# A change to a kernel

A Trainium2 kernel in raw Bass. Each change is traced through the code before it is run; then its result is given, and at the end why.

## The inputs

From the reference program:

~~~python
D_MODEL = 1024
BATCH = 1
SEQ = 512
DEPTH = 1
N_MOD = 6
GLA_HEADS = 4
GLA_DK = D_MODEL // 2
GLA_DV = D_MODEL
GLA_HEAD_K = GLA_DK // GLA_HEADS
GLA_HEAD_V = GLA_DV // GLA_HEADS
GLA_LOWRANK = 16
GLA_TAU = 16.0
GLA_CHUNK = 64
DIL_PATTERNS = ((128, 1), (512, 4), (2048, 16))
DIL_GROUPS = len(DIL_PATTERNS)
DIL_HEADS_PER_GROUP = 8
DIL_HEAD_DIM = 64
DIL_HEADS = DIL_GROUPS * DIL_HEADS_PER_GROUP
DIL_WIDTH = DIL_HEADS * DIL_HEAD_DIM
DIL_OUT = DIL_HEADS_PER_GROUP * DIL_HEAD_DIM
DIL_BLOCK = 128
REL_BUCKETS = 32
REL_MAX_DIST = 2048
IN_SPLITS = (GLA_DK, GLA_DK, GLA_DV, GLA_DV, GLA_LOWRANK, DIL_WIDTH, DIL_WIDTH, DIL_WIDTH, D_MODEL, D_MODEL)
IN_COLS = sum(IN_SPLITS)
MOE_GROUPS = 4
MOE_EXPERTS = 8
MOE_TOPK = 2
MOE_FF = D_MODEL // 2
LN_EPS = 1e-5
kernel_name = "hybrid_gla_dilated_attn_hmoe_deepnorm"
~~~

The reference program's inputs, by name, type and shape:

~~~text
x: float32 [1, 512, 1024]
c: float32 [1, 1024]
rel_bias: float32 [32, 24]
w_ada: float32 [1, 1024, 6144]
b_ada: float32 [1, 6144]
w_in: float32 [1, 1024, 9744]
w_gla_gate: float32 [1, 16, 512]
b_gla_gate: float32 [1, 512]
gla_norm: float32 [1, 1024]
w_proj_gla: float32 [1, 1024, 1024]
w_proj_attn: float32 [1, 512, 1024]
w_out: float32 [1, 1024, 1024]
ln1_g: float32 [1, 1024]
ln1_b: float32 [1, 1024]
w_router_group: float32 [1, 1024, 4]
b_router_group: float32 [1, 4]
w_router_expert: float32 [1, 1024, 32]
b_router_expert: float32 [1, 32]
w_exp_gate: float32 [1, 4, 8, 1024, 512]
w_exp_up: float32 [1, 4, 8, 1024, 512]
w_exp_down: float32 [1, 4, 8, 512, 1024]
ln2_g: float32 [1, 1024]
ln2_b: float32 [1, 1024]
~~~

## The kernel

This version passes the check below. Parts that the changes do not touch are left out, as marked.

~~~python
import concourse.bass as bass
from concourse import mybir
from contextlib import ExitStack
import math
import numpy as np
P = 128
D = 1024
S = 512
KD = D // P
NT = S // P
N_MOD = 6
GH, GDK, GDV = 4, 128, 256
CHUNK, SUB = 64, 16
NCH, NSUB = S // CHUNK, CHUNK // SUB
LOWRANK, TAU = 16, 16.0
GROUPS, HPG, DH = 3, 8, 64
# ... lines 17 to 32 left out
LRA = 3072
# ... lines 34 to 39 left out
NCONST = I32 + 32
IOTA = NCONST
NALL = NCONST + P
JB = (384, 256, 256)
JOFF = (0, 384, 640)
NJ = 896
def shape_constants():
# ... lines 47 to 55 left out
    c[:, E128:E128 + 32] = C * np.arange(32)
    c[:, J8:J8 + 8] = np.arange(8)
    c[:, EVEN:EVEN + 4] = 2 * np.arange(4)
    c[:, ROWREL:ROWREL + 8] = p + P * np.arange(8) - EMPTY_ROW
    c[:, IOTA:IOTA + P] = np.arange(P)
    c[:, I32:I32 + 32] = np.arange(32)
    return c
def t5_bucket(dist):
    exact = BUCKETS // 2
    d = np.maximum(dist, 1).astype(np.float32)
    big = exact + (np.log(d / np.float32(exact)) / np.float32(math.log(MAX_DIST / exact))
                   * np.float32(BUCKETS - exact)).astype(np.int32)
    return np.where(dist < exact, dist, np.minimum(big, BUCKETS - 1))
def bias_selectors():
    sel = np.zeros((BUCKETS + 1, NJ), np.float32)
    for g, (first, last, unit, every) in enumerate(((255, 128, 1, 1), (127, 127, 4, 1), (127, 127, 4, 4))):
        for j in range(JB[g]):
            m = first - j
            if 0 <= m <= last and m % every == 0:
                sel[t5_bucket(np.array(m * unit)), JOFF[g] + j] = 1.0
# ... lines 76 to 82 stand in the diff
    ctx = ExitStack()
    BASE = 16512
    def at(name, kb, shape, dt=f32):
        return nc.alloc_sbuf_tensor_at(name, shape, dt, offset=BASE + int(kb * 1024))
    def sem(name):
        return ctx.enter_context(nc.semaphore(name))
    def dram(name, shape, dt=f32):
        return nc.dram_tensor(name, shape, dt, kind="Internal").ap()
    uT = at("uT", 0, [P, KD, S])
    mT = at("mT", 0, [P, KD, S])
    ring = [at(f"ring{i}", 16 + 16 * i, [P, 8, 512]) for i in range(2)]
    qaT = at("qaT", 48, [P, GH, S])
    kaT = at("kaT", 56, [P, GH, S])
# ... lines 96 to 105 stand in the diff
    kg = [at(f"kg{i}", 104 + 24 * i, [P, 4, S]) for i in range(2)]
    vg = [at(f"vg{i}", 112 + 24 * i, [P, NT, 512]) for i in range(2)]
    x1 = at("x1", 96, [P, NT, D])
    mods = at("mods", 120, [P, 3, D])
    mod_g2 = at("mod_g2", 193.5, [P, D])
# ... lines 111 to 117 stand in the diff
    t2 = at("t2", 146, [P, S])
    t3 = at("t3", 148, [P, S])
    Bc = at("Bc", 150, [P, S])
    KI = at("KI", 152, [P, NCH, NSUB, CHUNK])
    St = at("St", 160, [P, NCH, GDV])
    gn_b = at("gn_b", 160, [P, D])
# ... lines 124 to 132 left out
    bias = at("bias", 189.5, [P, HPG, 256])
# ... lines 134 to 149 left out
    w_hi = [at(f"w_hi{n}", kb, [P, 2048], r32) for n, kb in enumerate(HI_AT)]
    FD = FF // P
    xg = [at(f"xg{i}", 144 + 4 * i, [P, D]) for i in range(2)]
    xT_hi = [at(f"xT_hi{i}", 152 + 8 * i, [P, KD, C], r32) for i in range(2)]
    xT_lo = [at(f"xT_lo{i}", 156 + 8 * i, [P, KD, C], r32) for i in range(2)]
# ... lines 155 to 158 left out
    yb = [at(f"yb{i}", 178 + 4 * i, [P, D]) for i in range(2)]
    ya = [at(f"ya{i}", 64 + 4 * i, [P, D]) for i in range(2)]
    yc = [at(f"yc{i}", 72 + 4 * i, [P, D]) for i in range(2)]
    r2 = [at(f"r2{i}", 80 + 4 * i, [P, D]) for i in range(2)]
    ln2gb = at("ln2gb", 88, [P, 2, D])
    cst = at("cst", 197.5, [P, NCONST])
    lraT = at("lraT", 202, [LOWRANK, S])
    wgg = at("wgg", 204, [LOWRANK, 512])
    rt_mask = at("rt_mask", 186, [P, 2, NT, NE])
    rt = at("rt", 187, [P, 10, NT, NE])
    rt_w = at("rt_w", 192, [P, 64])
# ... lines 170 to 176 stand in the diff
    bgl = sm[:, 16:20]
    Dl = sm[:, 20:28]
    ssq, rstd = sm[:, 28:32], sm[:, 32:36]
# ... lines 180 to 194 left out
    ident = cst[:, IDENT:IDENT + P]
    ones = cst[:, ONES:ONES + P]
    ps = ctx.enter_context(nc.psum_tensor("ps", [P, 8, 512], f32))
    def bank(i):
        return ps[:, i, :]
# ... lines 200 to 202 left out
    u2_d = dram("u2_d", [NROWS, D])
    x1_d = dram("x1_d", [S, D])
    y_d = dram("y_d", [NROWS, D])
    def cols(w, c0, n=512):
        return w[:, c0:c0 + n].rearrange("(k p) n -> p k n", p=P)
    items = []
    def ada(b):
# ... lines 210 to 217 stand in the diff
        zblk("qd", QD + 512 * g), zblk("kd", KDL + 512 * g), zblk("vd", VD + 512 * g)
    def wide(name, src, c0=0):
        items.append(("pe", src, (name, c0)))
    zblk("ga", GA), zblk("ga", GA + 512)
    ada(4), zblk("gd", GD)
    ada(5), zblk("gd", GD + 512)
    ada(6), wide("pg", cols(w_pg, 0), 0)
    ada(7), ada(10), ada(11), wide("pg", cols(w_pg, 512), 512)
    ada(8), wide("pa", w_pa.rearrange("(k p) n -> p k n", p=P))
    ada(9), wide("wo", cols(w_out, 0), 0)
    wide("wo", cols(w_out, 512), 512)
    slot, rank, before = {}, {}, {}
    first_gate = [n for n, it in enumerate(items) if it[2][0] == "ga"][0]
# ... lines 231 to 238 left out
    for n, it in enumerate(items):
        if it[0] == "dve":
# ... lines 241 to 248 stand in the diff
    def sum_all(b):
        steps.append(("sum", (b, 0, KD)))
# ... lines 251 to 253 left out
    for n, it in enumerate(items):
# ... lines 255 to 258 left out
    for o in sum(gla_q, []):
        z(o)
    g0 = sum(att_q[0:3], [])
    for h in range(GH):
        z(("gp", h, None))
        steps.append(("gla_args", h))
        z(g0[3 * h]), z(g0[3 * h + 1])
        steps.append(("gla_kt", h))
        steps.append(("gla_kv", h))
# ... lines 268 to 312 left out
    for ct in range(KD):
        z(("pg", ct, pgn[ct // 4]))
        steps.extend(between[ct])
    for t in range(4):
        z(("yattT", t, None))
    for ct in range(KD):
        z(("pa", ct, pan))
        if 1 <= ct <= 4:
            steps.append(("sum", (9, 2 * ct - 2, 2 * ct)))
    steps.append(("ada", 9))
    after_wo = {4: [("u2T", 0)], 5: [("lg", 0)], 6: [("u2T", 1)], 7: [("lg", 1), ("u2T", 2), ("lg", 2)]}
    for j in range(2 * NT):
        z(("wo", j, won[j % 2]))
        steps.extend(after_wo.get(j, []))
    steps.extend([("u2T", 3), ("lg", 3)])
    LAST = {}
    for i, o in enumerate(outs):
# ... lines 330 to 332 left out
    def freed(i):
        e = outs[i][0] in DVE_OUT
# ... lines 335 to 345 stand in the diff
    relb_one = sem("relb_one")
    gla_abs, gla_ln, gla_arg, gla_exp, gla_fac = sem("gla_abs"), sem("gla_ln"), sem("gla_arg"), sem("gla_exp"), sem("gla_fac")
    kt_ps, kt_sb, kv_ps, at_ps, st_sb, at_sb, o_ps, ssq_rdy, y_rdy = (sem(n) for n in (
        "kt_ps", "kt_sb", "kv_ps", "gatt_ps", "state_sb", "gatt_sb", "gla_o_ps", "ssq_rdy", "gla_y"))
    s_ps, s_sb, p_sb, pt_ps, pt_sb, pv_ps, og_rdy = (sem(n) for n in (
        "s_ps", "s_sb", "p_sb", "pt_ps", "pt_sb", "pv_ps", "og_rdy"))
    att_st = [sem("att_store0"), sem("att_store1")]
    att_ld, cm_m, cm_e, yatt_rdy, x1_in = sem("att_load"), sem("cm_max"), sem("cm_exp"), sem("yatt_rdy"), sem("x1_in")
    res_rdy, ln_in, u2_rdy, u2_st, u2T_ps, u2T_sb, lg_ps = (sem(n) for n in (
        "res_rdy", "ln_in", "u2_rdy", "u2_store", "u2T_ps", "u2T_sb", "logits_ps"))
    rt_ge, rt_gexp, rt_asg, rk_ps, oh_rdy, zero_rdy, ids_ps, idx_rdy, tab_rdy, x1_rdy = (sem(n) for n in (
        "rt_gargs", "rt_gexp", "rt_assign", "rank_ps", "onehot_rdy", "zero_rdy", "ids_ps", "idx_rdy", "tab_rdy", "x1_rdy"))
    w_in_sb = [sem(f"w_piece_in{n}") for n in range(NRAW)]
    w_hi_rdy, w_lo_rdy, w_used = sem("w_hi_rdy"), sem("w_lo_rdy"), sem("w_used")
    x1_st, x1_back, x_hi, h_hi = (sem(n) for n in ("x1_store", "x1_back", "moe_x_hi", "moe_h_hi"))
    xg_in = [sem("xg_in0"), sem("xg_in1")]
    pool_seen = sem("pool_seen")
    idxc_rdy, idxs_rdy, m_xt, m_xT, m_sig, m_gs, m_h, m_hps, m_hT, m_ya = (sem(n) for n in (
        "idxc_rdy", "idxs_rdy", "moe_xt_ps", "moe_xT_sb", "moe_sig", "moe_gs", "moe_h",
        "moe_ht_ps", "moe_hT_sb", "moe_y_sb"))
    y_st = [sem("y_store0"), sem("y_store1")]
    fin_in = [sem("fin_in0"), sem("fin_in1")]
    fin_use, fin_rdy, ln2_in = sem("fin_used"), sem("fin_rdy"), sem("ln2_in")
    out_st = [sem("out_store0"), sem("out_store1")]
    dve_own, act_own, pool_own = sem("dve_own"), sem("act_own"), sem("pool_own")
    own = {"dve": 0, "act": 0, "pool": 0}
    def kv_bank(c):
        half = GDV * (c // 2 % 2)
# ... lines 374 to 377 left out
    def freed_wait(pe, i):
        if i >= 2:
            e, v = freed(i - 2)
            pe.wait_ge(out_dve if e else out_act, v)
# ... lines 382 to 387 left out
    def token_tile(k, g, t):
        if g == 0:
            return uT[:, k, P * t:P * t + P]
        return uT[:, k, :].rearrange("p (l r) -> p r l", r=4)[:, t, :]
# ... lines 392 to 394 left out
    def last_pair(eng, before=0):
        return eng.value_load(tab_u[0:1, NCHUNK + 1 + before:NCHUNK + 2 + before], min_val=NE // 2 - 1 - before,
                              max_val=(NE + MAX_EXTRA) // 2 - 1 - before)
# ... lines 398 to 409 stand in the diff
                if items[m][0] == "dve":
                    sp.wait_ge(ring_dve, dve_rank[m] + 1)
                else:
                    sp.wait_ge(out_rdy, LAST[m] + 1)
# ... lines 414 to 417 left out
            if kind == "ada":
                b = items[n][2][1]
                r = ada_pos[b]
                if r >= 2:
                    sp.wait_ge(bpad_use, r - 1)
                if b == 4:
# ... lines 424 to 430 stand in the diff
                if slot[n] == AUX1:
                    for h in range(2):
                        sp.dma_start(aux1[h][:, :, :], items[n][1][:, KD // 2 * h:KD // 2 * h + KD // 2, :]).then_inc(ring_in[AUX1], 16)
                    return
            sp.dma_start(dst, items[n][1]).then_inc(ring_in[slot[n]], 16)
        n_items = len(items)
# ... lines 437 to 444 stand in the diff
            sp.dma_start(w_raw[n % NRAW][:, :], src[:, 2048 * h:2048 * h + 2048]).then_inc(w_in_sb[n % NRAW], 16)
        sp.wait_ge(out_dve, freed(max(j for j, o in enumerate(outs) if o[0] == "pa"))[1])
# ... lines 447 to 453 stand in the diff
            piece(4 + h, w_gate, 1, h)
        sp.wait_ge(out_dve, freed(max(j for j, o in enumerate(outs) if o[0] == "wo"))[1])
        for h in range(2):
            piece(6 + h, w_up, 1, h)
        sp.wait_ge(u2T_ps, 2 * NT)
        sp.wait_ge(u2_st, 32 * NT)
        for h in range(2):
            piece(8 + h, w_down, 0, h)
        sp.wait_ge(lg_ps, NT)
        for h in range(2):
            piece(10 + h, w_gate, 2, h)
        def stage(i, s, w_next=True):
            c = 2 * i + s
            e, e1, e0 = (sp.value_load(tab_u[0:1, bass.ds(x, 1)], min_val=0, max_val=NE - 1) for x in (c, c + 1, c - 1))
            todo = [(w_up, e), (w_down, e0)] + ([(w_gate, e1)] if w_next else [(w_down, e)])
            for j, (w, x) in enumerate(todo):
                for h in range(2):
                    n = 6 * s + 2 * j + h
                    sp.wait_ge(w_used, NRAW * i + n + 1)
                    piece(n, w, x, h)
        sp.wait_ge(tab_rdy, 1)
        last = last_pair(sp)
        with sp.Fori(1, last) as i:
# ... lines 477 to 479 left out
        stage(last, 1, w_next=False)
    @block.gpsimd
    def _(pool):
        def link(ins):
# ... lines 484 to 499 stand in the diff
        pool.wait_ge(brep_in, 16 * GROUPS)
        def load_bias(g):
# ... lines 502 to 506 left out
            src = bass.AP(brep_d[g].tensor, P - 1, [[HPG * JB[g] - 1, P], [JB[g], HPG], [1, n]])
            pool.dma_start(bias[:, :, 0:n], src).then_inc(bias_in, 16)
# ... lines 509 to 515 left out
        link(pool.memset(bpad[0][:, :], 0.0))
        link(pool.memset(bpad[1][:, :], 0.0))
        pool.sem_inc(zero_rdy, 1)
# ... lines 519 to 525 left out
        pool.wait_ge(ring_dve, ada_pos[10] + 1)
        pool.dma_start(x1[:, :, :], x.rearrange("(t p) d -> p t d", p=P)).then_inc(x1_in, 16)
        pool.wait_ge(yatt_rdy, 1)
        pool.wait_ge(out_rdy, [i for i, o in enumerate(outs) if o[0] == "yattT"][-1] + 1)
        pool.dma_start(ln_g[:, :], ln1_g.broadcast_to([P, D])).then_inc(ln_in, 16)
        pool.dma_start(ln_b[:, :], ln1_b.broadcast_to([P, D])).then_inc(ln_in, 16)
        pool.wait_ge(out_rdy, [i for i, o in enumerate(outs) if o[0] == "pa"][-1] + 1)
        pool.dma_start(wr_sb[:, :, :], w_router.rearrange("(k p) n -> p k n", p=P)).then_inc(ln_in, 16)
        pool.wait_ge(ada_out, ada_pos[11] + 1)
        pool.tensor_copy(mod_g2[:, :], mod_g2a[:, :]).then_inc(g2_kept, 1)
# ... lines 536 to 545 left out
        def gather(c, s):
            if not isinstance(c, int) or c >= 2:
                pool.wait_ge(m_xt, c - 1)
                pool.sem_inc(pool_seen, 1)
            rows = idx_u[:, c:c + 1] if isinstance(c, int) else idxc[s]
            if not isinstance(c, int):
                pool.tensor_copy(idxc[s], idx_u[:, bass.ds(c, 1)]).then_inc(idxc_rdy, 1)
                pool.wait_ge(idxc_rdy, c - 3)
                pool.sem_inc(pool_seen, 1)
            pool.indirect_dma_start(xg[s][:, :], None, u2_d, bass.IndirectOffsetOnAxis(ap=rows, axis=0),
                                    bounds_check=NROWS - 1, oob_is_err=False).then_inc(xg_in[s], 16)
        def scatter(c, s):
            pool.wait_ge(m_ya, 2 * c + 4)
            pool.sem_inc(pool_seen, 1)
            pool.tensor_copy(idxs[s], idx_u[:, bass.ds(c, 1)]).then_inc(idxs_rdy, 1)
            pool.wait_ge(idxs_rdy, c + 1)
            pool.sem_inc(pool_seen, 1)
# ... lines 563 to 569 left out
        last = last_pair(pool)
# ... lines 571 to 578 left out
        for s in range(2):
            pool.wait_ge(y_st[s], 16 * last + 16)
            pool.sem_inc(pool_seen, 1)
# ... lines 582 to 588 left out
    def _(pe):
        def tile_product(dst, lhs, rhs, n, done=None):
            for k in range(n):
                last = pe.matmul(dst, lhs(k), rhs(k), start=(k == 0), stop=(k == n - 1))
            if done is not None:
                last.then_inc(done, 1)
            return last
        pe.wait_ge(relb_one, 1)
        pe.wait_ge(bsel_in, 32)
        for g in range(GROUPS):
            dst = bank(2)[0:HPG, 0:JB[0]] if g == 0 else bank(3)[0:HPG, JOFF[g] - JOFF[1]:JOFF[g] - JOFF[1] + JB[g]]
# ... lines 600 to 606 stand in the diff
            freed_wait(pe, i)
            if n is not None:
# ... lines 609 to 619 stand in the diff
            elif kind == "yattT":
                pe.wait_ge(yatt_rdy, 1)
                yv = yatt[:, :, :, :].rearrange("p t h e -> p t (h e)")
                for t in range(NT):
# ... lines 624 to 631 stand in the diff
            elif kind in ("qa", "ka", "qd", "kd", "ga", "gd"):
                last = tile_product(dst, lambda k: w[:, k, qc], lambda k: uT[:, k, :], KD)
            elif kind in ("va", "ra"):
                last = tile_product(dst, lambda k: uT[:, k, qc], lambda k: w[:, k, :], KD)
            elif kind == "vd":
                g = group_of(n)
                last = tile_product(dst, lambda k: token_tile(k, g, q), lambda k: w[:, k, :], KD)
            elif kind == "pg":
                if q == 0:
                    pe.wait_ge(out_act, freed(max(j for j, o in enumerate(outs) if o[0] == "yT"))[1])
                qq = slice(P * (q % 4), P * (q % 4) + P)
                last = tile_product(dst, lambda k: w[:, k, qq], lambda k: yglaT[:, k, :], KD)
            elif kind == "pa":
                if q == 0:
                    pe.wait_ge(out_act, freed(max(j for j, o in enumerate(outs) if o[0] == "yattT"))[1])
                wv = w[:, :, :].rearrange("p (k a) n -> p k (a n)", a=2)
                last = tile_product(dst, lambda k: wv[:, k, qc], lambda k: yattT[:, k, :], 4)
            else:
                t = q // 2
                if q == 0:
                    pe.wait_ge(out_dve, freed(max(j for j, o in enumerate(outs) if o[0] == "pa"))[1])
                last = tile_product(dst, lambda k: mT[:, k, P * t:P * t + P], lambda k: w[:, k, :], KD)
            last.then_inc(out_rdy, 1)
        for kind, a in steps:
            if kind == "ada":
# ... lines 657 to 660 left out
                if r >= 1:
                    pe.wait_ge(ada_out, r)
                pe.matmul(bank(7), ones, acc[r % 2][:, :], start=True, stop=True).then_inc(ada_ps, 1)
# ... lines 664 to 672 left out
            elif kind == "gla_kv":
                if a == 0:
                    pe.wait_ge(bvec_rdy, 1)
                    pe.wait_ge(out_act, freed(max(j for j, o in enumerate(outs) if o[0] == "va"))[1])
# ... lines 677 to 702 left out
            elif kind == "S":
# ... lines 704 to 708 left out
                if j == 0:
                    last_v = max(i for i, o in enumerate(outs) if o[0] == "vd" and group_of(o[2]) == g)
                    pe.wait_ge(out_act, freed(last_v)[1])
# ... lines 712 to 746 left out
            elif kind == "lg":
                pe.wait_ge(u2T_sb, 2 * a + 2)
                pe.wait_ge(ln_in, 48)
                last = tile_product(bank(4)[:, 64 * a:64 * a + EG + NE], lambda k: u2T[:, k, P * a:P * a + P],
                                    lambda k: wr_sb[:, k, :], KD)
                last.then_inc(lg_ps, 1)
            elif kind == "PV":
# ... lines 754 to 760 left out
                for t in range(NT):
# ... lines 762 to 764 left out
                    m = 2 * t + 1 if g == 0 else t
                    last = pe.matmul(dst, PT[a % 2][:, m, :], v[:, t, DH * j:DH * j + DH],
# ... lines 767 to 773 stand in the diff
        for t in range(NT - 1):
            last = pe.matmul(bank(5)[:, NE * (t + 1):NE * NT].rearrange("p (t n) -> p t n", n=NE), ones,
# ... lines 776 to 783 left out
        def x_transposes(c, s, loads):
            pe.wait_ge(xg_in[s], 16 * loads)
            wait(pe, m_xT, c)
            for k in range(KD):
                last = pe.transpose(ps[:, 2 + k // 4, P * (k % 4):P * (k % 4) + P], xg[s][:, P * k:P * k + P], ident)
# ... lines 789 to 831 left out
        pe.sem_inc(w_used, NRAW)
# ... lines 833 to 837 left out
        last = last_pair(pe)
# ... lines 839 to 842 left out
        stage(last, 1, final=True)
    @block.scalar
    def _(act):
        def link(ins):
# ... lines 847 to 858 stand in the diff
            if kind in DVE_OUT and kind != "ra":
                return
            act.wait_ge(out_rdy, i + 1)
            if kind == "ra":
                m = sum(o[0] == "ra" for o in outs[:i])
                if m == 0:
                    act.wait_ge(bvec_out, 16)
                if m:
# ... lines 867 to 875 stand in the diff
            elif kind == "lra":
                last = act.copy(lraT[:, :], src[0:LOWRANK, :])
            elif kind == "qa":
                last = act.mul(qaT[:, q, :], src, GDK ** -0.5)
            elif kind == "ka":
                last = act.copy(kaT[:, q, :], src)
            elif kind == "va":
                c0 = items[n][2][1] - VA
                last = act.copy(va[:, q, c0:c0 + 512], src)
            elif kind in ("qd", "kd", "vd"):
# ... lines 886 to 888 left out
                if kind == "vd":
                    last = act.copy(vg[g % 2][:, q, :], src)
                else:
                    dst = (qg if kind == "qd" else kg)[g % 2][:, q, :]
                    last = act.copy(perm_out(dst, g), perm_in(src, g))
# ... lines 894 to 896 left out
            last.then_inc(out_act, 1)
        for kind, a in steps:
            if kind == "z":
                evac(a)
            elif kind == "gla_args":
                act.wait_ge(gla_abs, a + 1)
                link(act.activation(t2[:, :], t2[:, :], ACT.Exp, scale=-1.0))
                act.activation(t2[:, :], t2[:, :], ACT.Ln, bias=1.0).then_inc(gla_ln, 1)
# ... lines 905 to 910 left out
                act.activation(ki, ki, ACT.Exp, scale=1.0 / TAU).then_inc(gla_exp, 1)
            elif kind == "gla_o":
# ... lines 913 to 916 left out
                act.sem_inc(ssq_rdy, 1)
            elif kind == "S":
# ... lines 919 to 925 left out
                for t in range(NT):
                    w0, w1 = (0 if g == 0 and t else P if g == 0 else 0), (256 if g == 0 else P)
                    last = act.activation(Pr[a % 2][:, t, w0:w1], Ssb[a % 2][:, t, w0:w1], ACT.Exp,
                                          bias=nmx[a % 2][:, t:t + 1], accum_out=og[:, t, j, DH + 1:DH + 2])
                last.then_inc(p_sb, 1)
            elif kind == "PV":
# ... lines 932 to 935 left out
                act.sem_inc(og_rdy, 1)
# ... lines 937 to 951 left out
        def w_split(n, i):
# ... lines 953 to 956 left out
            act.copy(w_hi[n % NHI][:, :], w_raw[j][:, :]).then_inc(w_hi_rdy, 1)
# ... lines 958 to 961 left out
        def y_out(c, s, stored, pieces_after=10):
            act.wait_ge(w_used, 6 * c + (pieces_after + NRAW))
            wait(act, y_st[s], 16 * stored)
            act.copy(yb[s][:, 0:512], bank(5)).then_inc(m_ya, 1)
            act.copy(yb[s][:, 512:D], bank(6)).then_inc(m_ya, 1)
        def h_split(c):
            act.wait_ge(m_hps, c + 1)
            act.copy(hT_hi[:, :, :], bank(4).rearrange("p (f c) -> p f c", c=C)).then_inc(h_hi, 1)
# ... lines 970 to 988 left out
        act.sem_inc(m_ya, 2)
# ... lines 990 to 1007 left out
        last = last_pair(act)
# ... lines 1009 to 1011 left out
        stage(last, 0, last_pair(act, before=1))
        stage(last, 1, last, final=True)
        y_out(2 * last + 1, 1, last, pieces_after=6)
        act.dma_start(ln2gb[:, 0, :], ln2_g.broadcast_to([P, D])).then_inc(ln2_in, 16)
        act.dma_start(ln2gb[:, 1, :], ln2_b.broadcast_to([P, D])).then_inc(ln2_in, 16)
# ... lines 1017 to 1022 left out
    def _(dve):
        def link(ins):
            own["dve"] += 1
            ins.then_inc(dve_own, 1)
            dve.wait_ge(dve_own, own["dve"])
# ... lines 1028 to 1041 left out
        def ada_sum_up(b, k0, k1):
            n, r = ada_item[b], ada_pos[b]
            a = acc[r % 2]
            if k0 == 0:
                dve.wait_ge(ring_in[slot[n]], 32 if slot[n] == AUX1 else 16 * (rank[n] + 1))
                dve.wait_ge(bpad_in[r % 2], 16 * (r // 2 + 1))
                if r >= 2:
                    dve.wait_ge(ada_ps, r - 1)
            for k in range(k0, k1):
                ins = dve.scalar_tensor_tensor(out=a[:, :], in0=ada_rows(b, k), scalar=csil[:, k:k + 1],
                                               in1=(bpad[r % 2] if k == 0 else a)[:, :], op0=ALU.mult, op1=ALU.add)
                if k == 0:
                    ins.then_inc(bpad_use, 1)
                    dve.wait_ge(bpad_use, r + 1)
                elif k < KD - 1:
                    link(ins)
                else:
                    ins.then_inc(ada_sum, 1)
                    dve.wait_ge(ada_sum, r + 1)
            if k1 == KD:
                dve.sem_inc(ring_dve, 1)
# ... lines 1063 to 1069 stand in the diff
            kind, q, n = outs[i]
            src = bank(i % 2)
            if kind not in DVE_OUT or kind == "gp":
# ... lines 1073 to 1075 left out
            if kind == "ra":
                m = sum(o[0] == "ra" for o in outs[:i])
# ... lines 1078 to 1082 left out
                link(dve.tensor_tensor(d, src, sig_t[:, :], ALU.mult))
                link(dve.tensor_tensor(d, d, gn_b[:, c0:c0 + 512], ALU.mult))
                dve.sem_inc(out_dve, 1)
            elif kind == "pg":
                if q == 0:
                    dve.wait_ge(out_act, freed(max(j for j, o in enumerate(outs) if o[0] == "gd"))[1])
                dve.tensor_tensor(mT[:, q, :], src, sga[:, q, :], ALU.mult).then_inc(out_dve, 1)
            elif kind == "pa":
                link(dve.tensor_tensor(sgd[:, q, :], src, sgd[:, q, :], ALU.mult))
                link(dve.tensor_tensor(mT[:, q, :], mT[:, q, :], sgd[:, q, :], ALU.add))
                dve.sem_inc(out_dve, 1)
            else:
                t, half = q // 2, q % 2
# ... lines 1096 to 1102 stand in the diff
                    link(dve.tensor_tensor(mods[:, 2, :], ln_g[:, :], mods[:, 2, :], ALU.mult))
                    dve.wait_ge(out_rdy, i + 1)
                link(dve.tensor_tensor(lnt[0][:, hs], src, mods[:, 0, hs], ALU.mult))
                link(dve.scalar_tensor_tensor(out=x1[:, t, hs], in0=x1[:, t, hs], scalar=ALPHA, in1=lnt[0][:, hs],
                                              op0=ALU.mult, op1=ALU.add))
                dve.sem_inc(out_dve, 1)
                if half:
                    norm_rows(x1[:, t, :])
                    scale_rows(u2[:, t, :], x1[:, t, :], mods[:, 2, :], mods[:, 1, :]).then_inc(u2_rdy, 1)
# ... lines 1112 to 1122 left out
            link(dve.tensor_scalar(bnag[:, 1:2], bnag[:, 1:2], EPS, None, ALU.add))
            rsqrt(lrs, bnag[:, 1:2], rs_t[:, 0:1])
            link(dve.tensor_scalar(v, v, bnag[:, 0:1], lrs, ALU.subtract, ALU.mult))
# ... lines 1126 to 1145 stand in the diff
                gp = [i for i, o in enumerate(outs) if o[0] == "gp" and o[1] == a][0]
                dve.wait_ge(out_rdy, gp + 1)
                if a == 0:
                    dve.wait_ge(bvec_out, 16)
                    dve.wait_ge(out_act, freed(max(j for j, o in enumerate(outs) if o[0] == "ka"))[1])
# ... lines 1151 to 1153 left out
                dve.sem_inc(out_dve, 1)
# ... lines 1155 to 1159 left out
                link(dve.tensor_tensor_scan(Bc[:, :], cst[:, RESET:RESET + S], t1[:, :], 0.0, ALU.mult, ALU.add))
# ... lines 1161 to 1177 left out
            elif kind == "gla_kv":
                dve.wait_ge(at_ps, a + 1)
                dve.tensor_tensor(attT[:, :, :], bank(7)[:, 0:NT * CHUNK].rearrange("p (t s) -> p t s", s=CHUNK),
                                  bc(cst[:, GMASK:GMASK + CHUNK], 1, NT), ALU.mult).then_inc(at_sb, 1)
                dve.wait_ge(kv_ps, a + 1)
                link(dve.tensor_copy(St[:, 1, :], kv_bank(0)))
                for c in range(1, NCH - 1):
                    ins = dve.scalar_tensor_tensor(out=St[:, c + 1, :], in0=St[:, c, :], scalar=Dl[:, c:c + 1],
# ... lines 1186 to 1189 left out
                ins.then_inc(st_sb, 1)
            elif kind == "gla_o":
# ... lines 1192 to 1194 left out
                for t in range(NT):
                    ins = dve.scalar_tensor_tensor(out=va[:, t, GDV * a:GDV * a + GDV],
# ... lines 1197 to 1199 left out
                ins.then_inc(y_rdy, 1)
            elif kind == "S":
# ... lines 1202 to 1218 left out
                else:
                    link(dve.scalar_tensor_tensor(out=ssb[:, :, 0:P], in0=bank(2).rearrange("p (t k) -> p t k", k=P),
                                                  scalar=DH ** -0.5, in1=bc(bias[:, j, 0:P], 1, NT),
# ... lines 1222 to 1224 left out
            elif kind == "T":
# ... lines 1226 to 1232 left out
                else:
                    dve.tensor_copy(PT[a % 2][:, 0:4, :], bank(4).rearrange("p (m k) -> p m k", k=P)).then_inc(pt_sb, 1)
            elif kind == "ada":
# ... lines 1236 to 1242 stand in the diff
                f = [o[:, :, :, :].rearrange("p t h e -> p (t h) e") for o in O]
                yv = yatt[:, :, :, :].rearrange("p t h e -> p (t h) e")
                if a == 0:
# ... lines 1246 to 1249 left out
                    for g in range(3):
                        ins = dve.tensor_tensor(cmb[:, g, :], f[g][:, :, DH], cmb[:, 3, :], ALU.subtract)
                    ins.then_inc(cm_m, 1)
# ... lines 1253 to 1261 left out
                else:
                    link(dve.tensor_tensor(f[a][:, :, 0:DH], f[a][:, :, 0:DH], bc(cmb[:, a, :], 2, DH), ALU.mult))
                    link(dve.tensor_tensor(yv, yv, f[a][:, :, 0:DH], ALU.add))
                    if a == 2:
                        dve.sem_inc(yatt_rdy, 1)
# ... lines 1267 to 1292 left out
        link(dve.scalar_tensor_tensor(out=elm, in0=m1, scalar=3.0 * MASKED, in1=elm, op0=ALU.mult, op1=ALU.add))
# ... lines 1294 to 1344 left out
        dve.sem_inc(tab_rdy, 1)
# ... lines 1346 to 1390 left out
        last = last_pair(dve)
# ... lines 1392 to 1395 left out
        stage(last, 1, final=True)
        dve.wait_ge(ln2_in, 32)
        dve.wait_ge(x1_back, 16)
        for t in range(NT):
# ... lines 1400 to 1408 left out
            dve.sem_inc(fin_use, 1)
            norm_rows(r)
            link(scale_rows(r, r, ln2gb[:, 0, :], ln2gb[:, 1, :]))
            dve.sem_inc(fin_rdy, 1)
    ctx.close()
def kernel(x, c, rel_bias, w_ada, b_ada, w_in, w_gla_gate, b_gla_gate, gla_norm, w_proj_gla, w_proj_attn,
           w_out, ln1_g, ln1_b, w_router_group, b_router_group, w_router_expert, b_router_expert,
# ... lines 1416 to 1418 left out
    def a(v):
        return np.ascontiguousarray(np.asarray(v))
    def by_partition(w, rows, n):
        v = np.asarray(w[0]).reshape(NE, rows // P, P, n)
        return np.ascontiguousarray(v.transpose(0, 2, 1, 3)).reshape(NE, P, rows // P * n)
    def by_halves(w):
# ... lines 1425 to 1431 stand in the diff
        a(np.concatenate([np.asarray(b_router_group[0]), np.asarray(b_router_expert[0])])),
        by_partition(w_exp_gate, D, FF), by_partition(w_exp_up, D, FF), by_halves(w_exp_down),
# ... lines 1434 to 1437 left out
    for n, v in enumerate(feeds):
        arrays[f"in{n}"] = v
        args.append(nc.dram_tensor(f"in{n}", v.shape, mybir.dt.from_np(v.dtype), kind="ExternalInput").ap())
    out = nc.dram_tensor("out", (S, D), mybir.dt.float32, kind="ExternalOutput").ap()
    build(nc, *args, out)
    r = run_bass_kernel_spmd(nc, [arrays], core_ids=[0])
    return r.results[0]["out"].reshape(1, S, D)
~~~

## The check

Each version is built for the chip and then run in the instruction-level simulator with its race detector on. The run must end, and the outputs must be finite and agree with the reference within bounds. A version can fail by a data race, a semaphore race, a deadlock, NaN or inf, wrong values, a read of memory that it has not written, or a refusal by the build. The simulator fills memory that was never written with NaN and refuses most reads of bytes that still belong to an earlier tile.

## Change 1, to the kernel above

~~~diff
--- before.py
+++ after.py
@@ -76,7 +76,7 @@
             else:
                 sel[BUCKETS, JOFF[g] + j] = MASKED
     return sel
-def build(nc, x, c_col, rel_bias, w_ada, b_ada, w_in, w_gla_gate, b_gla, gla_norm, w_pg, w_pa, w_out,
+def build(nc, x, c_col, rel_bias, w_ada, b_ada, b_first, w_in, w_gla_gate, b_gla, gla_norm, w_pg, w_pa, w_out,
           ln1_g, ln1_b, w_router, b_router, w_gate, w_up, w_down, ln2_g, ln2_b, const, bias_sel, out):
     f32, u32 = mybir.dt.float32, mybir.dt.uint32
     ALU, ACT, AX = mybir.AluOpType, mybir.ActivationFunctionType, mybir.AxisListType
@@ -96,10 +96,13 @@
     yglaT = at("yglaT", 48, [P, KD, S])
     u2 = at("u2", 48, [P, NT, D])
     x_in = at("x_in", 64, [P, NT, D])
+    ada_w = [at(f"ada_w{b}", kb, [P, KD, 512]) for b, kb in enumerate((96, 112, 48, 80))]
+    first_acc = [at(f"first_acc{i}", 136 + 2 * i, [P, 512]) for i in range(4)]
+    mcol = at("mcol", 129, [P, 2, KD])
+    bcol = at("bcol", 129.25, [P, 2, KD])
     va = at("va", 64, [P, NT, D])
     sga = at("sga", 64, [P, KD, S])
     u2T = at("u2T", 64, [P, KD, S])
-    u_nat = at("u_nat", 80, [P, NT, D])
     sr = at("sr", 80, [P, NT, D])
     sgd = at("sgd", 80, [P, KD, S])
     qg = [at(f"qg{i}", 96 + 24 * i, [P, 4, S]) for i in range(2)]
@@ -111,7 +114,6 @@
     mod_g2a = at("mod_g2a", 132, [P, D])
     aux0 = at("aux0", 96, [P, KD, 512])
     aux1 = [at("aux1a", 112, [P, KD // 2, 512]), at("aux1b", 189.5, [P, KD // 2, 512])]
-    mods_a = at("mods_a", 120, [P, 2, D])
     acc = [at(f"acc{i}", 136 + 2 * i, [P, 512]) for i in range(2)]
     bpad = [at(f"bpad{i}", 140 + 2 * i, [P, 512]) for i in range(2)]
     t1 = at("t1", 144, [P, S])
@@ -170,7 +172,7 @@
     iota = at("iota", 207, [P, P])
     oh_pos = at("oh_pos", 156, [P, 2 * NT, P])
     oh_chunk = at("oh_chunk", 160, [P, 2, 2 * NT, NCHUNK])
-    lra_w = at("lra_w", 96, [P, KD, LOWRANK])
+    lra_w = at("lra_w", 128, [P, KD, LOWRANK])
     wr_sb = at("wr_sb", 168, [P, KD, EG + NE])
     sm = at("sm", 206, [P, 192])
     csil, ccol = sm[:, 0:8], sm[:, 8:16]
@@ -210,8 +212,6 @@
         items.append(("dve", cols(w_ada, 512 * b), ("ada", b)))
     def zblk(name, c0):
         items.append(("pe", cols(w_in, c0), (name, c0)))
-    for b in range(4):
-        ada(b)
     zblk("qa", QA), zblk("ka", KA)
     zblk("va", VA), zblk("va", VA + 512), zblk("ra", RA), zblk("ra", RA + 512)
     for g in range(GROUPS):
@@ -241,8 +241,8 @@
             dve_rank[n] = len(dve_rank)
     ada_pos = {items[n][2][1]: r for n, r in dve_rank.items()}
     ada_item = {it[2][1]: n for n, it in enumerate(items) if it[2][0] == "ada"}
-    outs = [("uT", k, None) for k in range(KD)]
-    steps = [st for b in range(4) for st in (("sum", (b, 0, KD)), ("ada", b))] + [("z", n) for n in range(KD)]
+    outs = []
+    steps = []
     def z(o):
         outs.append(o)
         steps.append(("z", len(outs) - 1))
@@ -335,11 +335,15 @@
         return e, sum((o[0] in DVE_OUT) == e for o in outs[:i + 1])
     ring_in = [sem(f"ring_in{i}") for i in range(4)]
     ring_dve = sem("ring_used_by_dve")
+    csil_in, ident_in = sem("csil_in"), sem("ident_in")
     small_in, x_load, gn_in, lraw_in, bpad_in = sem("small_in"), sem("x_load"), sem("gn_in"), sem("lraw_in"), [sem("bpad_in0"), sem("bpad_in1")]
     ada_sum, ada_ps, ada_out, bpad_use = sem("ada_sum"), sem("ada_ps"), sem("ada_out"), sem("bpad_used")
     g2_kept = sem("g2_kept")
     csil_act, csil_rdy = sem("csil_act"), sem("csil_rdy")
-    u_rdy = sem("u_rdy")
+    first_in = [sem(f"first_ada_in{n}") for n in range(8)]
+    xT_ps, xT_sb, col_ps, mcol_rdy = sem("xT_ps"), sem("xT_sb"), sem("mod_cols_ps"), sem("mod_cols")
+    first_sum, u_dve, u_act = sem("first_ada_sum"), sem("uT_by_dve"), sem("uT_by_act")
+    FIRST = (2, 3, 0, 1)
     out_rdy, out_act, out_dve, sig_rdy = sem("out_rdy"), sem("out_freed_act"), sem("out_freed_dve"), sem("sig_rdy")
     bias_ps, bvec_rdy, bvec_out, bias_in, bias_use = sem("bias_ps"), sem("bvec_rdy"), sem("bvec_out"), sem("bias_in"), sem("bias_used")
     bsel_in, brep_in = sem("bsel_in"), sem("brep_in")
@@ -398,12 +402,21 @@
     block = ctx.enter_context(nc.Block())
     @block.sync
     def _(sp):
-        sp.dma_start(ccol, c_col).then_inc(small_in, 16)
-        sp.dma_start(cst[:, :], const[:, 0:NCONST]).then_inc(small_in, 16)
-        sp.dma_start(iota[:, :], const[:, IOTA:IOTA + P]).then_inc(small_in, 16)
+        sp.dma_start(ccol, c_col).then_inc(csil_in, 16)
+        sp.dma_start(cst[:, :], const[:, 0:NCONST]).then_inc(ident_in, 16)
+        for j, b in enumerate(FIRST):
+            for h in range(2):
+                ks = slice(KD // 2 * h, KD // 2 * h + KD // 2)
+                sp.dma_start(ada_w[j][:, ks, :], cols(w_ada, 512 * b)[:, ks, :]).then_inc(first_in[2 * j + h], 16)
+            if j == 0:
+                sp.dma_start(x_in[:, :, :], x.rearrange("(t p) d -> p t d", p=P)).then_inc(x_load, 16)
+            if j == 1:
+                sp.dma_start(bcol[:, :, :], b_first).then_inc(small_in, 16)
+        sp.dma_start(lra_w[:, :, :], cols(w_in, LRA, LOWRANK)).then_inc(lraw_in, 16)
         sp.dma_start(bgl, b_gla).then_inc(small_in, 16)
         sp.dma_start(wgg[:, :], w_gla_gate).then_inc(small_in, 16)
         sp.dma_start(brt, b_router.unsqueeze(0).broadcast_to([P, EG + NE])).then_inc(small_in, 16)
+        sp.dma_start(iota[:, :], const[:, IOTA:IOTA + P]).then_inc(small_in, 16)
         def item(n):
             if before[n] is not None:
                 m = before[n]
@@ -424,7 +437,7 @@
                     sp.wait_ge(pv_ps, 2 * HPG)
                 if b == 10:
                     sp.wait_ge(pv_ps, 3 * HPG)
-                sp.wait_ge(zero_rdy, 1 if b < 4 else 2)
+                sp.wait_ge(zero_rdy, 1)
                 sp.dma_start(bpad[r % 2][0:1, :], b_ada[:, 512 * b:512 * b + 512]).then_inc(bpad_in[r % 2], 16)
                 if slot[n] == AUX0:
                     dst = aux0[:, :, :]
@@ -437,8 +450,7 @@
         for n in range(n_items):
             item(n)
             if n == 1:
-                sp.dma_start(x_in[:, :, :], x.rearrange("(t p) d -> p t d", p=P)).then_inc(x_load, 16)
-                sp.dma_start(lra_w[:, :, :], cols(w_in, LRA, LOWRANK)).then_inc(lraw_in, 16)
+                sp.wait_ge(mcol_rdy, 1)
                 sp.dma_start(gn_b[:, :], gla_norm.broadcast_to([P, D])).then_inc(gn_in, 16)
         def piece(n, w, e, h, i=0):
             src = w[e] if isinstance(e, int) else w[bass.ds(e, 1)].rearrange("e p m -> (e p) m")
@@ -447,7 +459,7 @@
         for h in range(2):
             piece(h, w_gate, 0, h)
         sp.wait_ge(out_rdy, len(outs))
-        sp.wait_ge(ring_dve, 2 * N_MOD)
+        sp.wait_ge(ring_dve, 2 * N_MOD - 4)
         for h in range(2):
             piece(2 + h, w_up, 0, h)
         for h in range(2):
@@ -484,16 +496,14 @@
             own["pool"] += 1
             ins.then_inc(pool_own, 1)
             pool.wait_ge(pool_own, own["pool"])
-        link(pool.memset(bpad[0][:, :], 0.0))
-        link(pool.memset(bpad[1][:, :], 0.0))
         link(pool.memset(relb[BUCKETS:BUCKETS + 1, :], 1.0))
         pool.sem_inc(relb_one, 1)
-        pool.sem_inc(zero_rdy, 1)
         pool.dma_start(relb[0:BUCKETS, :], rel_bias).then_inc(bsel_in, 16)
         pool.dma_start(bsel_sb[:, :], bias_sel).then_inc(bsel_in, 16)
         pool.wait_ge(bvec_rdy, 1)
         pool.dma_start(bvec_d, bvec_sb[:, :]).then_inc(bvec_out, 16)
         pool.wait_ge(bvec_out, 16)
+        pool.wait_ge(mcol_rdy, 1)
         for g in range(GROUPS):
             pool.dma_start(brep_d[g].rearrange("q (h j) -> q h j", j=JB[g]),
                            bass.AP(bvec_d.tensor, JOFF[g], [[0, P], [NJ, HPG], [1, JB[g]]])).then_inc(brep_in, 16)
@@ -600,7 +610,21 @@
             last = pe.matmul(dst, relb[:, HPG * g:HPG * g + HPG], bsel_sb[:, JOFF[g]:JOFF[g] + JB[g]],
                              start=True, stop=True)
         last.then_inc(bias_ps, 1)
-        pe.wait_ge(small_in, 96)
+        pe.wait_ge(ident_in, 16)
+        pe.wait_ge(x_load, 16)
+        for k in range(KD):
+            if k >= 2:
+                pe.wait_ge(xT_sb, k - 1)
+            for t in range(NT):
+                last = pe.transpose(bank(4 + k % 2)[:, P * t:P * t + P], x_in[:, t, P * k:P * k + P], ident)
+            last.then_inc(xT_ps, 1)
+        for j in range(4):
+            pe.wait_ge(first_sum, j + 1)
+            for q in range(4):
+                n = 4 * j + q
+                last = pe.matmul(bank(6 + j // 2)[:, n:n + 1], first_acc[j][:, P * q:P * q + P], ones[:, 0:1], start=True, stop=True)
+            last.then_inc(col_ps, 1)
+        pe.wait_ge(small_in, 80)
         def out_step(i):
             kind, q, n = outs[i]
             dst = bank(i % 2)
@@ -609,11 +633,7 @@
                 pe.wait_ge(ring_in[slot[n]], 16 * (rank[n] + 1))
             w = ring[slot[n]] if n is not None else None
             qc = slice(P * q, P * q + P)
-            if kind == "uT":
-                pe.wait_ge(u_rdy, NT)
-                for t in range(NT):
-                    last = pe.transpose(dst[:, P * t:P * t + P], u_nat[:, t, P * q:P * q + P], ident)
-            elif kind == "yT":
+            if kind == "yT":
                 pe.wait_ge(y_rdy, GH)
                 for t in range(NT):
                     last = pe.transpose(dst[:, P * t:P * t + P], va[:, t, P * q:P * q + P], ident)
@@ -624,8 +644,12 @@
                     last = pe.transpose(dst[:, P * t:P * t + P], yv[:, t, P * q:P * q + P], ident)
             elif kind == "lra":
                 pe.wait_ge(lraw_in, 16)
-                pe.wait_ge(out_act, KD)
-                last = tile_product(dst[0:LOWRANK, :], lambda k: lra_w[:, k, :], lambda k: uT[:, k, :], KD)
+                for k in range(KD):
+                    if k % 2:
+                        pe.wait_ge(u_act, k // 2 + 1)
+                    else:
+                        pe.wait_ge(u_dve, k // 2 + 1)
+                    last = pe.matmul(dst[0:LOWRANK, :], lra_w[:, k, :], uT[:, k, :], start=(k == 0), stop=(k == KD - 1))
             elif kind == "gp":
                 pe.wait_ge(out_act, freed([j for j, o in enumerate(outs) if o[0] == "lra"][0])[1])
                 last = pe.matmul(dst, wgg[:, qc], lraT[:, :], start=True, stop=True)
@@ -767,7 +791,7 @@
                                      start=not (g == 0 and t), stop=True)
                 last.then_inc(pv_ps, 1)
         pe.wait_ge(rt_asg, 1)
-        pe.wait_ge(ada_out, 2 * N_MOD)
+        pe.wait_ge(ada_out, 2 * N_MOD - 4)
         asg = rt[:, 0, :, :]
         pe.matmul(bank(7)[:, 0:NE * NT], ones, asg, start=True, stop=True)
         pe.matmul(bank(5)[:, 0:NE * NT], cst[:, TRI:TRI + P], asg, start=True, stop=False)
@@ -847,12 +871,19 @@
             own["act"] += 1
             ins.then_inc(act_own, 1)
             act.wait_ge(act_own, own["act"])
-        act.wait_ge(small_in, 96)
+        act.wait_ge(csil_in, 16)
         act.activation(csil, ccol, ACT.Sigmoid).then_inc(csil_act, 1)
         act.wait_ge(bias_ps, 1)
         act.copy(bvec_sb[:, 0:JB[0]], bank(2)[0:HPG, 0:JB[0]])
         link(act.copy(bvec_sb[:, JB[0]:NJ], bank(3)[0:HPG, 0:NJ - JB[0]]))
         act.sem_inc(bvec_rdy, 1)
+        for k in range(KD):
+            act.wait_ge(xT_ps, k + 1)
+            act.copy(uT[:, k, :], bank(4 + k % 2)).then_inc(xT_sb, 1)
+        act.wait_ge(mcol_rdy, 1)
+        act.wait_ge(xT_sb, KD)
+        for k in range(1, KD, 2):
+            act.activation(uT[:, k, :], uT[:, k, :], ACT.Identity, bias=mcol[:, 1, k:k + 1], scale=mcol[:, 0, k:k + 1]).then_inc(u_act, 1)
         def evac(i):
             kind, q, n = outs[i]
             src = bank(i % 2)
@@ -867,9 +898,7 @@
                     act.wait_ge(out_dve, freed([j for j, o in enumerate(outs) if o[0] == "ra"][m - 1])[1])
                 act.activation(sig_t[:, :], src, ACT.Sigmoid).then_inc(sig_rdy, 1)
                 return
-            if kind == "uT":
-                last = act.copy(uT[:, q, :], src)
-            elif kind == "yT":
+            if kind == "yT":
                 last = act.copy(yglaT[:, q, :], src)
             elif kind == "yattT":
                 last = act.copy(yattT[:, q, :], src)
@@ -1063,7 +1092,7 @@
         def ada_move(b):
             dve.wait_ge(ada_ps, ada_pos[b] + 1)
             mod, half = b // 2, slice(512 * (b % 2), 512 * (b % 2) + 512)
-            dst = mods_a[:, mod, half] if mod < 2 else mod_g2a[:, half] if mod == 5 else mods[:, mod - 2, half]
+            dst = mod_g2a[:, half] if mod == 5 else mods[:, mod - 2, half]
             add = 1.0 if mod in (1, 4) else 0.0
             dve.tensor_scalar(dst, bank(7), add, None, ALU.add).then_inc(ada_out, 1)
         def evac(i):
@@ -1096,7 +1125,7 @@
                 hs = slice(512 * half, 512 * half + 512)
                 if q == 0:
                     dve.wait_ge(x1_in, 16)
-                    dve.wait_ge(ada_out, 2 * N_MOD)
+                    dve.wait_ge(ada_out, 2 * N_MOD - 4)
                     dve.wait_ge(ln_in, 48)
                     link(dve.tensor_tensor(lnt[0][:, :], ln_b[:, :], mods[:, 2, :], ALU.mult))
                     dve.tensor_tensor(mods[:, 1, :], lnt[0][:, :], mods[:, 1, :], ALU.add)
@@ -1126,20 +1155,35 @@
         def scale_rows(o, v, g, b):
             link(dve.tensor_tensor(o, v, g, ALU.mult))
             return dve.tensor_tensor(o, o, b, ALU.add)
-        for b in range(4):
-            ada_sum_up(b, 0, KD)
-            if b:
-                ada_move(b - 1)
-        ada_move(3)
-        dve.wait_ge(ada_out, 4)
-        dve.wait_ge(x_load, 16)
-        for t in range(NT):
-            link(dve.tensor_tensor(u_nat[:, t, :], x_in[:, t, :], mods_a[:, 1, :], ALU.mult))
-            dve.tensor_tensor(u_nat[:, t, :], u_nat[:, t, :], mods_a[:, 0, :], ALU.add).then_inc(u_rdy, 1)
+        for j in range(4):
+            a = first_acc[j]
+            for k in range(KD):
+                if k % (KD // 2) == 0:
+                    dve.wait_ge(first_in[2 * j + 2 * k // KD], 16)
+                w = ada_w[j][:, k, :]
+                if k == 0:
+                    ins = dve.tensor_scalar(a[:, :], w, csil[:, 0:1], None, ALU.mult)
+                else:
+                    ins = dve.scalar_tensor_tensor(out=a[:, :], in0=w, scalar=csil[:, k:k + 1], in1=a[:, :],
+                                                   op0=ALU.mult, op1=ALU.add)
+                if k < KD - 1:
+                    link(ins)
+                else:
+                    ins.then_inc(first_sum, 1)
+        dve.wait_ge(small_in, 80)
+        dve.wait_ge(col_ps, 2)
+        link(dve.scalar_tensor_tensor(out=mcol[:, 0, :], in0=bank(6)[:, 0:KD], scalar=1.0, in1=bcol[:, 0, :],
+                                      op0=ALU.add, op1=ALU.add))
+        dve.wait_ge(col_ps, 4)
+        dve.tensor_tensor(mcol[:, 1, :], bank(7)[:, KD:2 * KD], bcol[:, 1, :], ALU.add).then_inc(mcol_rdy, 1)
+        dve.wait_ge(mcol_rdy, 1)
+        dve.wait_ge(xT_sb, KD)
+        for k in range(0, KD, 2):
+            dve.tensor_scalar(uT[:, k, :], uT[:, k, :], mcol[:, 0, k:k + 1], mcol[:, 1, k:k + 1], ALU.mult, ALU.add).then_inc(u_dve, 1)
         Bb = Bc[:, :].rearrange("p (m s) -> p m s", s=SUB)
         Bch = Bc[:, :].rearrange("p (c s) -> p c s", s=CHUNK)
         Bref = Bc[:, :].rearrange("p (c i s) -> p c i s", c=NCH, i=NSUB)[:, :, :, SUB // 2 - 1]
-        for kind, a in steps[8:]:
+        for kind, a in steps:
             if kind == "z":
                 evac(a)
             elif kind == "gla_args":
@@ -1236,7 +1280,7 @@
                 ada_move(a)
             elif kind == "sum":
                 if a[0] == 4:
-                    dve.wait_ge(zero_rdy, 2)
+                    dve.wait_ge(zero_rdy, 1)
                 ada_sum_up(*a)
             elif kind == "combine":
                 O = [Og[0], O1, O2]
@@ -1425,7 +1469,8 @@
         v = np.asarray(w[0]).reshape(NE, FF // P, P, 2, 512)
         return np.ascontiguousarray(v.transpose(0, 2, 3, 1, 4)).reshape(NE, P, FF // P * D)
     feeds = [
-        a(x[0]), a(np.asarray(c).reshape(KD, P).T), a(rel_bias), a(w_ada[0]), a(b_ada), a(w_in[0]), a(w_gla_gate[0]),
+        a(x[0]), a(np.asarray(c).reshape(KD, P).T), a(rel_bias), a(w_ada[0]), a(b_ada),
+        a(np.asarray(b_ada)[0, 0:2 * D].reshape(2, KD, P)[::-1].transpose(2, 0, 1)), a(w_in[0]), a(w_gla_gate[0]),
         a(np.asarray(b_gla_gate).reshape(GH, GDK).T), a(gla_norm), a(w_proj_gla[0]), a(w_proj_attn[0]), a(w_out[0]),
         a(ln1_g), a(ln1_b),
         a(np.concatenate([np.asarray(w_router_group[0]), np.asarray(w_router_expert[0])], axis=1)),
~~~

### Trace

1. The hunks, in order.
- `build` gains `b_first`.
- New tiles (KiB above BASE): `ada_w` 96-112, 112-128, 48-64, 80-96; `first_acc` 136-144; `mcol` 129; `bcol` 129.25. `u_nat` and `mods_a` go, and `lra_w` moves from 96 to 128.
- Items lose `ada(0..3)`. `outs` and `steps` start empty.
- Semaphores: `csil_in`, `ident_in`, eight `first_in`, `xT_ps`, `xT_sb`, `col_ps`, `mcol_rdy`, `first_sum`, `u_dve`, `u_act` are new; `u_rdy` goes.
- SP: new opening loads, the `zero_rdy` target becomes 1, a `mcol_rdy` wait after item 1, and `ring_dve` to 8.
- Pool: the first two memsets and one `zero_rdy` increment go; a `mcol_rdy` wait comes before `brep`.
- PE: transposes of x through banks 4/5, column sums in banks 6/7, lra waits per k.
- ACT and DVE: copy uT, then modulate it in place. `ada_out` targets become 8.
- Host: one more feed.

2. Arithmetic of the new mod columns. `FIRST = (2, 3, 0, 1)`. For j=0, q=0..3, `n` is 0..3; for j=1 it is 4..7, both in `bank(6)`. For j=2,3 `n` is 8..15 in `bank(7)`. The product `first_acc[j][:, 128q:128q+128]` transposed times a ones column sums over partitions, giving channel 128q+m on partition m. Blocks 2,3 are mod 1, the old multiplier, which had 1.0 added; `mcol[:, 0]` adds 1.0 and `bcol[:, 0]`. The host's `[::-1]` puts b_ada's second D first and the transpose gives [P, 2, KD]. Blocks 0,1 go to `mcol[:, 1]`, read at `[:, KD:2 * KD]`. The numbers match, and the argument order `b_ada, b_first, w_in` agrees with the feeds.

3. Does `start=True` on sixteen one-column products damage neighbours? Each clears bits over the bank. The Trainium skill's PSUM page says that only bits are cleared and data stays. Each column is a complete product, never accumulated onto, so the values survive.

4. Bank access. DVE reads bank 6 after `col_ps` 2, when PE can only be writing bank 7; it reads bank 7 after `col_ps` 4. ACT reads banks 4/5 at the same time. For k=2 PE waits `xT_sb` 1 (bank 4 copied), for k=7 it waits 6 (k=5 copied out of bank 5). No engine pair meets in one bank here. Each of the two DVE adds has one PSUM and one SBUF tensor input, which is legal.

5. Counts at the start. `small_in`: bcol, bgl, wgg, brt, iota make 5 × 16 = 80, waited as 80 by PE and DVE. `csil_in` and `ident_in` have one DMA each. `first_in[2 * j + 2 * k // KD]`: k=0 gives 2j, k=4 gives 2j+1, matching SP's `2 * j + h`. Each is a single-DMA semaphore, so 16 means landed. DVE's own preparation of `csil` lies in left-out lines; whether any names `small_in` cannot be read.

6. Who covers `cst` for DVE now that `small_in` no longer includes it? DVE waits `col_ps`, incremented by PE after `pe.wait_ge(ident_in, 16)`. ACT's later use of small tiles follows `mcol_rdy`, which DVE raises after `small_in` 80. The lost waits are recovered transitively.

7. DVE chain in `first_acc`. k=0 writes with `tensor_scalar`, so nothing unwritten is read. k=0..6 use `link`, ordering each read-after-write; k=7 raises `first_sum`, and the next j uses another accumulator. PE waits `first_sum` j+1. `link(...)` on `mcol[:, 0]`, then `dve.wait_ge(mcol_rdy, 1)`, orders both halves before their use as scalars.

8. uT in place. ACT writes eight copies with `xT_sb`; both modulators wait `xT_sb` KD and `mcol_rdy`. ACT takes k=1,3,5,7, DVE 0,2,4,6, so the rows are disjoint. lra waits: k=0 `u_dve` 1, k=1 `u_act` 1, k=4 `u_dve` 3, k=7 `u_act` 4. Could qa read uT before lra? The order of `gla_q` is left out, but the old code also held its all-of-uT wait, `out_act` KD, in lra. After lra all eight are known on PE.

9. Overlaps of the new tiles. `ada_w[2]` lies under `qaT`/`kaT`, `ada_w[3]` under `sr`, `ada_w[0]` and `[1]` under qg0/kg0/vg0/qg1. Every later writer follows an out product, PE's lra follows `u_dve`, and that follows all of DVE's weight reads. `va` over `x_in`: the transposes precede on PE and ACT has seen `xT_ps` 8. `mcol` and `lra_w` under kg1: lra's waits for `u_dve` 4 and `u_act` 4 end the mcol reads, and lra's own completion is seen before ACT evacuates later outs. `lra_w` takes 512 bytes, ending at 128.5, clear of mcol at 129; mcol takes 64 bytes, clear of bcol. `ada_w[1]` ends at 128. The places of `relb`, `bsel_sb`, `bvec_sb` are left out, so overlap with them cannot be tested.

10. `first_acc[2..3]` alias both `bpad` tiles. Their early memsets are gone, so who zeroes them? The retained pair `link(pool.memset(bpad[0]...))`, `bpad[1]`, then `pool.sem_inc(zero_rdy, 1)`, which is now the only increment. SP's bpad DMA and DVE's block 4 wait for 1. Pool first passes `mcol_rdy`, hence `col_ps` 4, so PE has finished reading `first_acc`.

11. Renumbered ada. Blocks 4,5,6,7,10,11,8,9 have r=0..7. r=0: `bpad_in[0]` 16, `bpad_use` 1, `ada_sum` 1. r=2: SP waits `bpad_use` 1, DVE waits `ada_ps` 1 before acc[0] is rewritten. r=7: PE waits `ada_out` 7. Totals are 8 for `ring_dve` and `ada_out`, equal to `2 * N_MOD - 4`. Four items removed keep the parity of r. acc[0] over vg1 at r=0: SP's printed `pv_ps` 2*HPG wait precedes the bpad DMA whose `bpad_in` DVE awaits.

12. Bank 7 at r=0 has no `ada_out` wait. Its last users are the GLA outputs, which DVE reads and marks with `y_rdy`; PE's matching wait is in left-out lines, unchanged. Bank 7's first GLA use follows lra, hence `mcol_rdy`. Banks 0/1: outs 0 and 1 need no wait, since nothing used them earlier. `freed` recounts from `outs` itself.

13. Deadlock? SP stops after item 1 on `mcol_rdy`, but ada_w, x_in, bcol, lra_w and all small loads are issued above it. PE bias needs only Pool's first DMAs; ACT passes `bias_ps`, then copies; PE then sums; DVE raises `mcol_rdy`. Pool's wait for it follows its `bvec_out`. No cycle. `steps[8:]` became `steps`, matching the removed eight ada steps.

14. Weighing. No printed line shows a fault. The riskiest new access is the use of `mcol` and uT by two engines, closed by `wait_ge(mcol_rdy, 1)` with `wait_ge(xT_sb, KD)` and lra's per-k waits. What remains is unseen placement of the bias tiles and any left-out `small_in` wait. The forecast is a pass.

Verdict before the run: it passes the check (chance of passing: 86 in 100).

### Result

The version passed the check. It also gave the right result on a Trainium2 chip.

## Why change 1 passed

A near version failed with a semaphore race:

~~~text
SemaphoreRace: DVE (I-4575) waits for semaphore $120 first_ada_in >= 16, which can be met by SP (I-193) (incremented it to 16) and also by SP (I-202) (incremented it to 128): on hardware the wait may pass after either.
~~~

From that version to this one:

~~~diff
--- before.py
+++ after.py
@@ -341,5 +341,6 @@
     g2_kept = sem("g2_kept")
     csil_act, csil_rdy = sem("csil_act"), sem("csil_rdy")
-    first_in, xT_ps, xT_sb, col_ps, mcol_rdy = sem("first_ada_in"), sem("xT_ps"), sem("xT_sb"), sem("mod_cols_ps"), sem("mod_cols")
+    first_in = [sem(f"first_ada_in{n}") for n in range(8)]
+    xT_ps, xT_sb, col_ps, mcol_rdy = sem("xT_ps"), sem("xT_sb"), sem("mod_cols_ps"), sem("mod_cols")
     first_sum, u_dve, u_act = sem("first_ada_sum"), sem("uT_by_dve"), sem("uT_by_act")
     FIRST = (2, 3, 0, 1)
@@ -407,5 +408,5 @@
             for h in range(2):
                 ks = slice(KD // 2 * h, KD // 2 * h + KD // 2)
-                sp.dma_start(ada_w[j][:, ks, :], cols(w_ada, 512 * b)[:, ks, :]).then_inc(first_in, 16)
+                sp.dma_start(ada_w[j][:, ks, :], cols(w_ada, 512 * b)[:, ks, :]).then_inc(first_in[2 * j + h], 16)
             if j == 0:
                 sp.dma_start(x_in[:, :, :], x.rearrange("(t p) d -> p t d", p=P)).then_inc(x_load, 16)
@@ -622,5 +623,5 @@
             for q in range(4):
                 n = 4 * j + q
-                last = pe.matmul(bank(7)[:, n:n + 1], first_acc[j][:, P * q:P * q + P], ones[:, 0:1], start=True, stop=True)
+                last = pe.matmul(bank(6 + j // 2)[:, n:n + 1], first_acc[j][:, P * q:P * q + P], ones[:, 0:1], start=True, stop=True)
             last.then_inc(col_ps, 1)
         pe.wait_ge(small_in, 80)
@@ -1159,5 +1160,5 @@
             for k in range(KD):
                 if k % (KD // 2) == 0:
-                    dve.wait_ge(first_in, 32 * j + 16 * (2 * k // KD) + 16)
+                    dve.wait_ge(first_in[2 * j + 2 * k // KD], 16)
                 w = ada_w[j][:, k, :]
                 if k == 0:
@@ -1172,5 +1173,5 @@
         dve.wait_ge(small_in, 80)
         dve.wait_ge(col_ps, 2)
-        link(dve.scalar_tensor_tensor(out=mcol[:, 0, :], in0=bank(7)[:, 0:KD], scalar=1.0, in1=bcol[:, 0, :],
+        link(dve.scalar_tensor_tensor(out=mcol[:, 0, :], in0=bank(6)[:, 0:KD], scalar=1.0, in1=bcol[:, 0, :],
                                       op0=ALU.add, op1=ALU.add))
         dve.wait_ge(col_ps, 4)
~~~

The easiest place to break is how DVE learns that each half of each first weight block has landed. SP issues eight such DMAs. Here each one increments its own semaphore, `first_in[2 * j + h]`, once by 16, and DVE waits with `dve.wait_ge(first_in[2 * j + 2 * k // KD], 16)`. For j=0 that is index 0 at k=0 and index 1 at k=4; for j=3 it is 6 and 7. Only the named half can meet its wait.

The near version put all eight on one semaphore, 8 × 16 = 128, and waited for `32 * j + 16 * (2 * k // KD) + 16`, so first for 16. The message says that this wait can be met by SP (I-193), which brought the count to 16, and also by SP (I-202), which brought it to 128. The last increment is likely that of the eighth weight DMA.

The rule is in the message and in the Trainium skill's DMA page: DMAs need not complete in issue order, and when DMAs in flight share a semaphore, a later one's engine completions can fill the count. DVE could then multiply weights that have not landed. Wrong numbers from the near version on a chip: not run.

The trace in hindsight. The forecast was right. Step 5 decided it: it matched SP's index to DVE's and noted that each `first_in` belongs to a single DMA, "so 16 means landed". It gave this one line, while step 14 named the shared use of `mcol` and uT as the riskiest access.

Recount: `small_in` is 5 × 16 = 80, and the remaining ada total is 12 - 4 = 8.

Steps 5, 8, 9 and 12 left doubts on unprinted lines: a possible `small_in` wait, the order of `gla_q`, the places of the bias tiles, and PE's wait before bank 7. The passing run settles them for this version in the simulator, and the chip run gave the right result.

To carry over. When a change lets a consumer start on the first of several DMAs in flight, check that every increment of the semaphore that an intermediate wait does not count is ordered after the wait, or after the increments that it counts; a wait for the full total leaves no such increment.
